# Two-layer adaptive-norm transformer with convolutions, differential attention and squared-ReLU MLP

A Trainium2 kernel in Tile, and a series of changes to it. Each change is traced through the code, then its result is given.

The kernel keeps the activations transposed in eight `xT` tiles of 128 features by 512 tokens, and for each of two layers it runs a mixer (gated convolution, short convolution, differential attention) and an MLP. Every large product splits both operands into a high and a low F32R part and accumulates the passes of `PASSES` in one PSUM bank. The large products are emitted in a straight line; `mm` advances a clock by one step for every 4096 streamed columns, and `run_due` then resumes the generators (`rope`, `softmax`, `attend`, `w_split` and others) whose step has come. The order of this emission sets the order in which tiles of one tag are first written. Tile adds the semaphores and grants the slots: 16 of `qk`, 8 of `cv`, 8 of `o`, 7 of `f`, 5 of `at`, and PSUM banks 3 of `mm`, 2 of `s` and 3 of `t`.

## The inputs

The reference program's inputs, by name, type and shape:

~~~text
x: float32 [1, 512, 1024]
c: float32 [1, 1024]
positions: int32 [1, 512]
w_ada: float32 [2, 1024, 6144]
b_ada: float32 [2, 6144]
norm_mix_g: float32 [2, 1024]
w_in: float32 [2, 1024, 8704]
conv_a_w: float32 [2, 31, 512]
conv_a_b: float32 [2, 512]
ln_a_g: float32 [2, 512]
ln_a_b: float32 [2, 512]
w_a_out: float32 [2, 512, 1024]
conv_b_w: float32 [2, 3, 512]
w_b_out: float32 [2, 512, 1024]
lam_q1: float32 [2, 64]
lam_k1: float32 [2, 64]
lam_q2: float32 [2, 64]
lam_k2: float32 [2, 64]
subln_g: float32 [2, 128]
w_c_out: float32 [2, 1024, 1024]
w_out: float32 [2, 1024, 1024]
norm_mlp_g: float32 [2, 1024]
w_ff1: float32 [2, 1024, 4096]
w_ff2: float32 [2, 4096, 1024]
final_g: float32 [1024]
~~~

## The kernel

This version passes the check below. Parts that the changes do not touch are left out, as marked.

~~~python
import heapq
import math
from contextlib import ExitStack
import concourse.bass as bass
import concourse.tile as tile
from concourse import mybir
from concourse.masks import make_identity
from concourse._compat import with_exitstack
F32 = mybir.dt.float32
F32R = mybir.dt.float32r
I32 = mybir.dt.int32
AF = mybir.ActivationFunctionType
ALU = mybir.AluOpType
AX = mybir.AxisListType
P = 128
D = 1024
S = 512
L = 2
KD = D // P
NTB = S // P
NH = 8
DFF = 4096
CA_K = 31
CB_K = 3
EPS = 1e-6
NEG = -1.0e30
NF = 3
STEP = 4096
WDELAY = 1
LAM = 2
ON_DVE = ((2, 3), (1, 5), (8, 3), (3, 7))
START = (
    "i0 a0 y1 x1 a1 a2 y0 i1 y2 a3 v0 a4 x2 v7 y3 a5 v5 e0 y4 y7 y6 y5 v3 n h2 d0 r0 h0 l2 z "
    "h3 a6 l0 s0 c0 h1 l3 l1 x6 b t0 q0 m0 e1 d1 h4 x4 h7 l4 h6 e2 r1 l6 p2 p3 s1 a7 c1 p0 t1 "
    "p1 q1 r2 h5 d2 h8 m1 h9 s2 c2 l5 p6 h12 p5 h11 l8 l7 t2 e3 p4 d3 p7 h13 q2 m2 r3 l11 l9 "
    "l12 h10 l10 h14 s3 c3 p8 h15 t3 i2 l14 p11 p9 l15 q3 m3 p10 p12 l13 h16 p13 l16 p14 p15"
)
QSTEP, COMB, AWAIT, PWAIT, PERIOD = 2, 2, 3, 4, 9
CPACE, ADA0, ADA1, APACE = 0.71, 2.36, 2.19, 1.62
ADA_BR = 0
FIRST = 2
RWAIT = 2
RDELAY = (0, 1, 1)
CLOSE_MLP = (
    "P1a0 P0a0 P0a1 R0a P2a0 P2a1 R2a P1a1 S2a R1a S1a S0a P0b0 P0b1 C0a X0 V0a R0b P1b0 B0a "
    "P1b1 U3a U0a P2b0 U2a R1b L0a L3a U1a P2b1 U5a L2a L1a X1 F0a0 F1a0 R2b S0b U4a S1b U7a "
    "S2b C0b U6a L5a L4a V0b L6a F2a0 B0b L7a U1b U0b U3b U2b F1a1 L0b L1b L3b U6b F0a1 L2b "
    "U4b F2a1 U5b F0b0 U7b L4b F1b0 L5b L6b L7b F0b1 F2b0 F1b1 X2 F2b1"
)
CLOSE_MIX = (
    "P1a0 P0a0 P0a1 R0a P2a0 P2a1 R2a P1a1 S2a R1a S1a S0a P0b0 P0b1 C0a X0 V0a R0b P1b0 B0a "
    "P1b1 U3a U0a P2b0 U2a R1b L0a L3a U1a P2b1 U5a L2a L1a X1 F0a0 F1a0 R2b S0b U4a S1b U7a "
    "S2b C0b U6a L5a L4a V0b L6a F2a0 B0b L7a U1b U0b U3b U2b F1a1 L0b L1b L3b U6b F0a1 L2b "
    "U4b F2a1 U5b F0b0 U7b L4b F1b0 L5b L6b L7b F0b1 F2b0 F1b1 X2 F2b1"
)
C_BADA, C_NMIX, C_NMLP, C_CAB, C_LNG, C_LNB, C_CBW, C_SUB, C_FG = 0, 48, 56, 64, 68, 72, 76, 88, 89
NROW = 97
SH_M, SC_M, G_M, SH_F, SC_F, G_F = range(6)
@with_exitstack
def kernel_body(
# ... lines 61 to 66 left out
):
    nc = tc.nc
    V, A, T, G = nc.vector, nc.scalar, nc.tensor, nc.gpsimd
    PS = bass.MemoryType.PSUM
    const = ctx.enter_context(tc.tile_pool(name="const", bufs=1))
    xpool = ctx.enter_context(tc.tile_pool(name="xpool", bufs=1))
    slots = ctx.enter_context(tc.tile_pool(name="slots", bufs=1))
    wraw = ctx.enter_context(tc.tile_pool(name="wraw", bufs=2))
    wpool = ctx.enter_context(tc.tile_pool(name="wpool", bufs=3))
    adap = ctx.enter_context(tc.tile_pool(name="adap", bufs=3))
    small = ctx.enter_context(tc.tile_pool(name="small", bufs=4))
    psum = ctx.enter_context(tc.tile_pool(name="psum", bufs=1, space=PS))
    cnt = [0]
    def nm(s):
        cnt[0] += 1
        return f"{s}{cnt[0]}"
    SLOTS = dict(h=16, qk=16, o=8, v=8, at=5, cv=8, f=7)
    def slot(tag, dt=F32, shape=None):
        return slots.tile(shape or [P, S], dt, tag=tag, name=nm(tag), bufs=SLOTS[tag])
    def ftile(dt=F32, shape=None):
        return slot("f", dt, shape)
    def ps_mm():
        return psum.tile([P, S], F32, tag="mm", name=nm("mm"), bufs=3)
    def ps_s():
        return psum.tile([P, S], F32, tag="s", name=nm("s"), bufs=2)
    def ps_t():
        return psum.tile([P, S], F32, tag="t", name=nm("t"), bufs=3)
    def stile(n, dt=F32):
        return small.tile([P, n], dt, tag="st", name=nm("st"), bufs=24)
    tasks = []
    clock = [0, 0, 0]
    def spawn(g, delay=0):
        heapq.heappush(tasks, (clock[0] + delay, clock[1], g))
        clock[1] += 1
    def run_due():
        while tasks and tasks[0][0] <= clock[0]:
            g = heapq.heappop(tasks)[2]
            try:
                d = next(g)
            except StopIteration:
                continue
            spawn(g, max(1, d))
    def step():
        clock[0] += 1
        run_due()
    def mm(ps, lhsT, rhs, start, stop, n):
        T.matmul(ps, lhsT, rhs, start=start, stop=stop)
        clock[2] += n
        if clock[2] >= STEP:
            clock[2] -= STEP
            step()
    def pacer(p):
        left = 0.0
        while True:
            left += p()
            n = int(left)
            left -= n
            yield n
    ident = const.tile([P, P], F32, name="ident")
    make_identity(nc, ident)
    inv1024 = const.tile([P, 1], F32, name="inv1024")
    V.memset(inv1024, 1.0 / D)
    inv512 = const.tile([P, 1], F32, name="inv512")
    V.memset(inv512, 1.0 / 512)
    ones1 = const.tile([P, 1], F32, name="ones1")
    V.memset(ones1, 1.0)
    nhalf = const.tile([P, 4], F32, name="nhalf")
    V.memset(nhalf, -0.5)
    mask = const.tile([P, S], F32, name="mask")
# ... lines 136 to 142 left out
    def params(l, eng=None):
        prm[l] = const.tile([P, NROW], F32, name=f"prm{l}")
# ... lines 145 to 159 left out
        for gi, grp in enumerate(groups):
            c0, n = grp[0][0], sum(g[1] for g in grp)
            prow = ftile(F32, [n, P])
            for r0, m_, src in grp:
                G.dma_start(prow[r0 - c0 : r0 - c0 + m_, :], src)
            yield 15
            pt = ps_t()
            T.transpose(pt[:, :n], prow, ident[:n, :n])
            yield 1
            V.tensor_copy(prm[l][:, c0 : c0 + n], pt[:, :n])
            written.add((l, gi))
            yield 1
        V.tensor_scalar(out=subg[:, l : l + 1], in0=prm[l][:, C_SUB : C_SUB + 1],
                        scalar1=1.0 - lam_init[l], scalar2=None, op0=ALU.mult)
        written.add((l, "sub"))
    def taps(l):
        crow = ftile(F32, [CA_K * 4, P])
        G.dma_start(crow, conv_a_w[l].rearrange("k (a p) -> (k a) p", p=P))
        yield 4
        pt = ps_t()
        T.transpose(pt[:, : CA_K * 4], crow, ident[: CA_K * 4, : CA_K * 4])
        yield 5
        caw[l] = const.tile([P, CA_K * 4], F32, name=f"caw{l}")
        V.tensor_scalar(out=caw[l], in0=pt[:, : CA_K * 4], scalar1=0.5, scalar2=None, op0=ALU.mult)
    lam_init = [0.8 - 0.6 * math.exp(-0.3 * l) for l in range(L)]
    nlam = const.tile([P, 2], F32, name="nlam")
    subg = const.tile([P, 2], F32, name="subg")
    def lambdas():
        lq, lk = slot("at", F32, [1, L, 2, 64]), slot("at", F32, [1, L, 2, 64])
        for j, (a, b) in enumerate(((lam_q1, lam_k1), (lam_q2, lam_k2))):
            G.dma_start(lq[:, :, j, :], a[None, :, :])
            G.dma_start(lk[:, :, j, :], b[None, :, :])
# ... lines 192 to 194 left out
        V.tensor_reduce(out=ls[0:1, :], in_=lq.rearrange("p l j d -> p (l j) d"), op=ALU.add, axis=AX.X)
        ones = ftile(F32, [1, P])
        V.memset(ones, 1.0)
        yield 1
        A.activation(le[0:1, :], ls[0:1, :], AF.Exp)
        yield 1
        for l in range(L):
            V.scalar_tensor_tensor(
                out=ll[0:1, l : l + 1], in0=le[0:1, 2 * l + 1 : 2 * l + 2], scalar=-lam_init[l],
                in1=le[0:1, 2 * l : 2 * l + 1], op0=ALU.add, op1=ALU.subtract)
        yield 2
        pt = ps_t()
        T.matmul(pt[:, 0:2], ones, ll[0:1, :], start=True, stop=True)
        yield 1
        V.tensor_copy(nlam, pt[:, 0:2])
        written.add("lam")
    ada = [const.tile([P, 48], F32, name=f"ada{l}") for l in range(L)]
    gsc = [const.tile([P, 16], F32, name=f"gsc{l}") for l in range(L)]
    cact = const.tile([P, 8], F32, name="cact")
    ada_known = [set() for _ in range(L)]
    def ada_done(l, q, n, sm):
        v = q // 8
        dst = ada[l][:, q : q + n]
        ada_known[l].update(range(q, q + n))
        assert (l, 1 if v == SC_F else 0) in written and (l, 0) in written
        V.tensor_tensor(dst, sm, prm[l][:, C_BADA + q : C_BADA + q + n], op=ALU.add)
        if v in (SC_M, SC_F):
# ... lines 222 to 227 left out
    def ada_product(part, r, k):
        if k == 0:
            V.tensor_scalar(out=part, in0=r, scalar1=cact[:, 0:1], scalar2=None, op0=ALU.mult)
        else:
            V.scalar_tensor_tensor(out=part, in0=r, scalar=cact[:, k : k + 1], in1=part,
                                   op0=ALU.mult, op1=ALU.add)
    def ada_task(vs, pace):
        todo = [(l, v, half, k) for l, v in vs for half in range(2) for k in range(8)]
        raw, fetched = [], [0]
        def fetch():
            if fetched[0] == len(todo):
                return
            l, v, half, k = todo[fetched[0]]
            fetched[0] += 1
            r = adap.tile([P, 512], F32, tag="araw", name=nm("araw"))
            nc.sync.dma_start(r, w_ada[l, k * P : k * P + P, v * D + half * 512 : v * D + half * 512 + 512])
            raw.append(r)
        def total(part, l, q):
            yield 1
            pt = ps_t()
            for j in range(4):
                T.transpose(pt[:, j * P : (j + 1) * P], part[:, j * P : (j + 1) * P], ident)
            fetch()
            yield 1
            sm = stile(4)
            V.tensor_reduce(out=sm, in_=pt.rearrange("p (a b) -> p a b", a=4), op=ALU.add, axis=AX.X)
            ada_done(l, q, 4, sm)
# ... lines 255 to 258 left out
        for l, v, half, k in todo:
            while hold[0] or not raw:
                yield 1
            r = raw.pop(0)
            if k == 0:
                part = r
# ... lines 265 to 267 left out
            if k == 7:
                spawn(total(part, l, v * 8 + half * 4))
            n = next(pc)
            if n:
                yield n
    def wspecs(l):
        s = []
        wi = w_in[l]
        for hp in range(NH // 2):
            s.append(((wi, 2560 + hp * 256, 8), (wi, 3584 + hp * 256, 8)))
            s.append((wi, 4608 + hp * 256, -8))
        for j in range(2):
            s.append((wi, j * 256, 8))
            s.append((wi, 512 + j * 256, 8))
        for j in range(2):
            for base in (1536, 2048, 1024):
                s.append((wi, base + j * 256, 8))
        for br, wb, kk in ((2, w_c_out, 8), (1, w_b_out, 4), (0, w_a_out, 4)):
            for j in range(4):
                s.append(((wi, 5632 + br * 1024 + j * 256, 8), (wb[l], j * 256, kk)))
        for j in range(4):
            s.append((w_out[l], j * 256, 8))
        for ch in range(4):
            last = l == L - 1 and ch == 3
            s += [(w_ff1[l], ch * 1024 + j * 256, 8) for j in range(4)]
            s += [(w_ff2[l][ch * 1024 : (ch + 1) * 1024, :], j * 256, -8 if last else 8) for j in range(4)]
        return s
    specs, chunks = [], []
    for l in range(L):
        for sp in wspecs(l):
            grp = sp if isinstance(sp[0], tuple) else (sp,)
            chunks += [(len(specs) + g, hh) for hh in range(2) for g in range(len(grp))]
            specs += grp
    raws, wready = [], []
    wnext, spare = [0], set()
    def raw_issue():
        if len(raws) < len(specs):
            src, c0, kk = specs[len(raws)]
            raw = wraw.tile([P, 8, 256], F32, tag="raw", name=nm("raw"))
            nc.sync.dma_start(raw[:, : abs(kk), :],
                              src[:, c0 : c0 + 256].rearrange("(k p) e -> p k e", p=P))
            raws.append(raw)
    def w_split(extra=None):
        if wnext[0] >= len(chunks):
            return
        n, hh = chunks[wnext[0]]
        wnext[0] += 1
        raw, kk = raws[n], specs[n][2]
        if kk < 0:
            shape, rs = [P, 4, 256], raw[:, 4 * hh : 4 * hh + 4, :]
            n_k = 4
        else:
            shape, rs = [P, 8, P], raw[:, :kk, hh * P : (hh + 1) * P]
            n_k = kk
        if extra:
            half = [P, n_k // 2] + shape[2:]
            his = [slot(extra, F32R, half) for _ in range(2)]
            parts = [(hf, rs[:, i * half[1] : (i + 1) * half[1], :]) for i, hf in enumerate(his)]
        else:
            hi = wpool.tile(shape, F32R, tag="wh", name=nm("wh"))
            parts = [(hi[:, :n_k, :], rs)]
        for h_, r_ in parts:
            A.copy(h_, r_)
        yield 1
        if extra:
            los = [slot(extra, F32R, half) for _ in range(2)]
        else:
            lo = wpool.tile(shape, F32R, tag="wl", name=nm("wl"))
            los = [lo[:, :n_k, :]]
        for l_, (h_, r_) in zip(los, parts):
            V.tensor_tensor(l_, r_, h_.bitcast(F32), op=ALU.subtract)
        wready.append(([h_[:, k, :] for h_, _ in parts for k in range(n_k // len(parts))],
                       [l_[:, k, :] for l_ in los for k in range(n_k // len(parts))], extra))
        if hh == 1:
            raw_issue()
    def getw():
        return wready.pop(0)
    def release(w, d=WDELAY):
        if w[2] is None or w[2] in spare:
            spawn(w_split(w[2]), d)
    PASSES = ((0, 0), (0, 1), (1, 0))
    def proj(ps, w, act, t0=0, t1=S, k0=0, k1=None):
        kk = len(w[0])
        k1 = kk if k1 is None else k1
        for k in range(k0, k1):
            for i, (a, b) in enumerate(PASSES):
                mm(ps[:, t0:t1], w[a][k], act[k][b][:, t0:t1],
                   k == 0 and i == 0, k == kk - 1 and i == 2, t1 - t0)
    def product(act, evac, *args):
        w = getw()
        pp = ps_mm()
        proj(pp, w, act)
        release(w)
        spawn(evac(pp, *args))
        run_due()
    def rsqrt_small(v, n):
        y = stile(n)
        G.tensor_tensor(y, v[:, :n], nhalf[:, :n], op=ALU.pow)
        return y
    def colsum(tiles, w, t0=0, t1=S):
        n = (t1 - t0) // P
        pt = ps_t()
        for b in range(n):
            for i, tl in enumerate(tiles):
                T.matmul(pt[:, b : b + 1], tl[:, t0 + b * P : t0 + (b + 1) * P], w,
                         start=i == 0, stop=i == len(tiles) - 1)
        return pt
    def bcast(col, n):
        pt = ps_t()
        for b in range(n):
            T.transpose(pt[:, b * P : (b + 1) * P], col[:, b : b + 1].to_broadcast([P, P]), ident)
        return pt
    def rstd(ms, n):
        v = stile(n)
        V.tensor_scalar(out=v, in0=ms[:, :n], scalar1=EPS, scalar2=None, op0=ALU.add)
        return rsqrt_small(v, n)
    def split(src, res, tags=("qk", "qk")):
        hi = slot(tags[0], F32R)
        A.copy(hi, src)
        yield 1
        lo = slot(tags[1], F32R)
        V.tensor_tensor(lo, src, hi.bitcast(F32), op=ALU.subtract)
        res.append((hi, lo))
    xT = [xpool.tile([P, S], F32, name=f"xT{k}") for k in range(KD)]
    def modulate(l, f, rb, hh, ks, t0=0, t1=S):
        sv = (SH_M if f == 0 else SH_F) * 8
        assert all(q + k in ada_known[l] for k in ks for q in (sv, sv + 8))
# ... lines 395 to 409 left out
    def new_h():
        return [(slot("h", F32R), slot("h", F32R)) for _ in range(KD)]
    def resid(e, g, pp, t0=0, t1=S):
        V.scalar_tensor_tensor(out=xT[e][:, t0:t1], in0=pp[:, t0:t1], scalar=g[:, e : e + 1],
                               in1=xT[e][:, t0:t1], op0=ALU.mult, op1=ALU.add)
    def sumsq(e, acc, t0, t1):
        if e == 0:
            A.activation(acc[:, t0:t1], xT[e][:, t0:t1], AF.Square)
            return
        sq = ftile()
        A.activation(sq[:, t0:t1], xT[e][:, t0:t1], AF.Square)
        yield 1
        V.tensor_tensor(acc[:, t0:t1], acc[:, t0:t1], sq[:, t0:t1], op=ALU.add)
    def closing(lg, v, act, l, f, evac):
# ... lines 424 to 427 left out
        def out(pp, e):
            resid(e, g, pp)
            yield 3
            yield from sumsq(e, acc, 0, S)
# ... lines 432 to 444 left out
        def resid_half(i, ab):
            t = t0[ab]
            resid(5 + i, g, pps[i], t, t + 256)
            sq[i, ab] = sumsq(5 + i, acc, t, t + 256)
            next(sq[i, ab])
        def rstd_half(ab):
            col[ab] = rstd(col[ab], 2)
        def high(k, ab):
            t = t0[ab]
            u[k] = ftile()
            V.scalar_tensor_tensor(
                out=u[k][:, :256], in0=xT[k][:, t : t + 256], scalar=gsc[l][:, f * 8 + k : f * 8 + k + 1],
                in1=rb[ab][:, :256], op0=ALU.mult, op1=ALU.mult)
            A.activation(h[k][0][:, t : t + 256], u[k][:, :256], AF.Identity,
                         bias=ada[l][:, sv + k : sv + k + 1])
        def low(k, ab):
            t = t0[ab]
            V.scalar_tensor_tensor(
                out=h[k][1][:, t : t + 256], in0=u.pop(k)[:, :256], scalar=ada[l][:, sv + k : sv + k + 1],
                in1=h[k][0][:, t : t + 256].bitcast(F32), op0=ALU.add, op1=ALU.subtract)
        def follow(i, ab, half):
            if i == len(w1):
                w1.append(getw())
                pp.append(ps_mm() if i == 2 else ps_s())
            proj(pp[i], w1[i], h, t0[ab], t0[ab] + 256, 4 * half, 4 * half + 4)
            if ab == "b" and half:
                release(w1[i])
                spawn(evac(pp[i], i))
                run_due()
        def done(i):
            release(we[i], RDELAY[i])
            if i == 2:
                spare.clear()
            run_due()
        units = dict(
            P=lambda i, ab, half: proj(pps[i], we[i], act, t0[ab], t0[ab] + 256, 4 * half, 4 * half + 4),
            R=resid_half,
            S=lambda i, ab: next(sq[i, ab], None),
            C=lambda i, ab: col.update({ab: colsum([acc], inv1024, t0[ab], t0[ab] + 256)}),
            V=lambda i, ab: rstd_half(ab),
            B=lambda i, ab: rb.update({ab: bcast(col[ab], 2)}),
            U=high, L=low, F=follow, X=done,
# ... lines 487 to 521 left out
    def ending(act):
# ... lines 523 to 526 left out
        def scale0(b, y):
            A.activation(xn[2 * b], xn[2 * b], AF.Copy, scale=y)
            nc.sync.dma_start(o2[b * P : (b + 1) * P, 0:512], xn[2 * b])
        def scale1(b, y):
            V.tensor_scalar(out=xn[2 * b + 1], in0=xn[2 * b + 1], scalar1=y[:, 0:1], scalar2=None,
                            op0=ALU.mult)
            nc.sync.dma_start(o2[b * P : (b + 1) * P, 512:1024], xn[2 * b + 1])
        def last(b, j, pp):
# ... lines 535 to 546 left out
            if j == 3:
                if late:
                    scale1(*late.pop())
                v = stile(1)
                V.scalar_tensor_tensor(out=v, in0=ss[b][:, 3:4], scalar=1.0 / D, in1=pre[b],
# ... lines 552 to 559 left out
        def some(pp, b, half, w):
            for k in range(4):
                for i, (x_, y_) in enumerate(PASSES):
                    mm(pp[:, :256], act[4 * half + k][x_][:, b * P : (b + 1) * P], w[y_][k],
                       half == 0 and k == 0 and i == 0, half == 1 and k == 3 and i == 2, 256)
        def bank():
            nb[0] += 1
            return ps_mm() if nb[0] % 5 < 3 else ps_s()
        for j in range(3):
            w = getw()
# ... lines 570 to 581 left out
            for half in range(2):
                some(pp, b, half, w[half])
            last(b, 3, pp)
    cos_t = const.tile([P, S], F32, name="cos_t")
    sin_t = const.tile([P, S], F32, name="sin_t")
    def rope(pp, res, j):
        t, sw = ftile(), ftile()
        A.copy(t, pp)
        for q in range(4):
            nc.sync.dma_start(sw[32 * q : 32 * q + 32, :], t[32 * (q ^ 1) : 32 * (q ^ 1) + 32, :])
        yield 1
        u = ftile()
        V.tensor_tensor(u, t, cos_t, op=ALU.mult)
        yield 2
        V.tensor_tensor(sw, sw, sin_t, op=ALU.mult)
        V.tensor_tensor(u, u, sw, op=ALU.add)
        yield 1
        d0, d1 = slot("qk", F32R), slot("qk", F32R)
        A.copy(d0, u)
        A.copy(d1[64:, :], u[64:, :])
        yield 1
        if j % 2 == 0:
            lo = slot("qk", F32R)
            V.tensor_tensor(lo, u, d0.bitcast(F32), op=ALU.subtract)
            src = (d0, d1)
        else:
            lo = u.bitcast(F32R)
            V.tensor_tensor(lo, u, d0.bitcast(F32), op=ALU.subtract)
            src = (u, u)
        nc.sync.dma_start(d0[64:, :].bitcast(F32), src[0][:64, :].bitcast(F32))
        nc.sync.dma_start(d1[:64, :].bitcast(F32), src[1][64:, :].bitcast(F32))
        yield RWAIT
        res.append((d0, d1, lo))
    def values(pp, res):
        yield from split(pp, res, ("v", "v"))
    def softmax(l, i, sps, l0, a):
        n = (i + 1) * P
        yield 1
        nb = stile(2)
        p = []
        for cc in range(2):
            pp = slot("cv")
            V.tensor_tensor_reduce(
                out=pp[:, :n], in0=sps[cc][:, :n], in1=mask[:, S - n :], op0=ALU.add,
                op1=ALU.min, scale=-0.125, scalar=3.0e38, accum_out=nb[:, cc : cc + 1])
            p.append(pp)
        yield 1
        s1 = stile(1)
        for cc in range(2):
            A.activation(p[cc][:, :n], p[cc][:, :n], AF.Exp, bias=nb[:, cc : cc + 1],
                         scale=-1.0, accum_out=l0[:, i : i + 1] if cc == 0 else s1)
        yield COMB
        r = stile(1)
        assert "lam" in written
        V.reciprocal(r, s1)
        V.scalar_tensor_tensor(out=r, in0=r, scalar=nlam[:, l : l + 1], in1=l0[:, i : i + 1],
                               op0=ALU.mult, op1=ALU.mult)
        V.scalar_tensor_tensor(out=p[0][:, :n], in0=p[1][:, :n], scalar=r[:, 0:1],
                               in1=p[0][:, :n], op0=ALU.mult, op1=ALU.add)
        a.append(p[0])
    def weights_t(pt, n, hi, lo):
        yield 1
        A.copy(hi[:, :n], pt[:, :n])
        yield 1
        V.tensor_tensor(lo[:, :n], pt[:, :n], hi[:, :n].bitcast(F32), op=ALU.subtract)
    def attend(l, hd, q, k, v, res):
        a = []
        l0 = stile(4)
        for i in range(NTB):
            n = (i + 1) * P
            sps = [ps_s(), ps_s()]
            blk = slice(i * P, (i + 1) * P)
            for cc in range(2):
                r = slice(64 * cc, 64 * cc + 64)
                T.matmul(sps[cc][:, :n], q[cc][:, blk], k[cc][:, :n], start=True, stop=False)
                T.matmul(sps[cc][:, :n], q[2][r, blk], k[cc][r, :n], start=False, stop=True)
            spawn(softmax(l, i, sps, l0, a))
            yield QSTEP
        yield AWAIT
        tiles = [None] * NTB
        for js in ((0,), (1, 3), (2,)):
            pt = ps_t()
            off = 0
            hi, lo = slot("at", F32R) if js[0] < 2 else None, slot("at", F32R)
            w2 = 2 * P
            if js[0] == 2:
                hi, lo = lo[:, :w2], lo[:, w2:]
            for j in js:
                w = S - j * P
                for i in range(j, NTB):
                    T.transpose(pt[:, off + (i - j) * P : off + (i - j + 1) * P],
                                a[i][:, j * P : (j + 1) * P], ident)
                tiles[j] = (hi[:, off : off + w], lo[:, off : off + w])
                off += w
            spawn(weights_t(pt, off, hi, lo))
            yield 1
        yield PWAIT
        po = ps_t()
        for j in range(NTB):
            for i, (x_, y_) in enumerate(PASSES):
                c0 = j % 2 * 256 + hd % 2 * P
                T.matmul(po[:, j * P :], v[j // 2][x_][:, c0 : c0 + P], tiles[j][y_],
                         start=j == 0 and i == 0, stop=j == NTB - 1 and i == 2)
        yield 1
        of = slot("o")
        A.copy(of, po)
        yield 1
        pt = ps_t()
        for b in range(NTB):
            T.transpose(pt[:, b * P : (b + 1) * P], of[:, b * P : (b + 1) * P], ident)
        yield 1
        ss = stile(4)
        for b in range(NTB):
            A.activation(pt[:, b * P : (b + 1) * P], pt[:, b * P : (b + 1) * P], AF.Square,
                         scale=128.0**-0.5, accum_out=ss[:, b : b + 1])
        yield 4
        e = stile(4)
        G.tensor_tensor(e, l0, l0, op=ALU.mult)
        G.tensor_scalar(out=e, in0=e, scalar1=EPS, scalar2=None, op0=ALU.mult)
        G.tensor_tensor(e, e, ss, op=ALU.add)
        y = rsqrt_small(e, 4)
        yield 2
        rb = bcast(y, 4)
        yield 1
        assert (l, "sub") in written
        V.scalar_tensor_tensor(out=of, in0=of, scalar=subg[:, l : l + 1], in1=rb,
                               op0=ALU.mult, op1=ALU.mult)
        res[hd] = of
    def mixer(l, h, qk, nfirst):
        oh = [None] * NH
        oo, glu, cv, yb, ya = [], [], [None] * 4, [], []
        for hp in range(NH // 2):
            if hp:
                qk, nfirst = [], 0
            for j in range(nfirst, 4):
                product(h, rope, qk, j)
            wv = [getw(), getw()]
            v2 = []
            for bb in range(2):
                pp = ps_mm()
                for b in range(2):
                    ts_ = slice((2 * bb + b) * P, (2 * bb + b + 1) * P)
                    for k in range(KD):
                        for i, (x_, y_) in enumerate(PASSES):
                            mm(pp[:, b * 256 : b * 256 + 256], h[k][x_][:, ts_],
                               wv[k // 4][y_][k % 4],
                               k == 0 and i == 0, k == KD - 1 and i == 2, 256)
                spawn(values(pp, v2))
            release(wv[0])
            release(wv[1], WDELAY + 3)
            def pair(hp, qk, v2):
                while len(qk) < 4:
                    yield 1
                if hp == 0 and FIRST:
                    yield FIRST
                spawn(attend(l, 2 * hp, qk[0], qk[1], v2, oh))
                yield PERIOD
                spawn(attend(l, 2 * hp + 1, qk[2], qk[3], v2, oh))
            spawn(pair(hp, qk, v2))
            run_due()
        def heads_split():
            for hd in range(NH):
                while oh[hd] is None:
                    yield 1
                yield from split(oh[hd], oo)
                yield 1
        spawn(heads_split(), 8)
        def conv():
            assert (l, 1) in written
            pc = pacer(lambda: pace["conv"])
            for j in range(4):
                while len(glu) <= j:
                    yield 1
                ac = cv[j] = slot("cv")
                for s in range(CA_K):
                    kk = CA_K - 1 - s
                    wk = caw[l][:, kk * 4 + j : kk * 4 + j + 1]
                    if s == 0:
                        V.tensor_scalar(out=ac, in0=glu[j], scalar1=wk,
# ... lines 761 to 769 left out
        def conv_norm():
            tot = ftile()
            V.tensor_tensor(tot, cv[0], cv[1], op=ALU.add)
            yield 1
# ... lines 774 to 777 left out
            mb = ps_t()
            T.matmul(mb, inv512.to_broadcast([P, P]), tot, start=True, stop=True)
            yield 3
            lacc = ftile()
            for j in range(4):
                V.tensor_tensor(cv[j], cv[j], mb, op=ALU.subtract)
                yield 1
                if j == 0:
# ... lines 786 to 809 left out
            if l == 0:
                pace["ada"] = ADA1
        def keep(pp, res):
            t = ftile()
            A.copy(t, pp)
            res.append(t)
            return
            yield
        def gate_a(pp, p1, i):
            th = slot("v")
            A.activation(th, pp, AF.Tanh, scale=0.5)
            yield 4
            V.scalar_tensor_tensor(out=th, in0=th, scalar=1.0, in1=p1[i],
                                   op0=ALU.add, op1=ALU.mult)
            glu.append(th)
# ... lines 825 to 848 left out
        def short_out(pp, acs, jj):
            V.tensor_tensor(acs[jj], acs[jj], pp, op=ALU.mult)
            yield 2
            yield from split(acs[jj], yb, ("o", "o"))
# ... lines 853 to 863 left out
        def gate(pp, br, e, tg):
            t = slot("at") if br == 0 and e < 5 else ftile()
            A.activation(t, pp, AF.Tanh, scale=0.5)
            tg.append(t)
            return
            yield
        def branch(pp, br, e, tg):
            t = tg[e % 2]
            V.scalar_tensor_tensor(out=t, in0=t, scalar=1.0, in1=pp, op0=ALU.add, op1=ALU.mult)
            if br == 0:
                m.append(t)
            elif br == 1:
                V.tensor_tensor(m[e], m[e], t, op=ALU.add)
            else:
                V.scalar_tensor_tensor(out=m[e], in0=t, scalar=0.5, in1=m[e],
                                       op0=ALU.mult, op1=ALU.add)
                yield 1
                yield from split(m[e], merged)
# ... lines 882 to 892 left out
    def relu2(pp, f, tags):
        r = ftile()
        A.activation(r, pp, AF.Relu)
        A.activation(r, r, AF.Square)
        yield from split(r, f, tags)
    def ff_tags(ch, j):
        return ("qk", "qk") if ch % 2 == 0 else ("o", "o") if j < 4 else ("v", "v")
    def mlp(l, h, f, nfirst):
        g = ada[l][:, G_F * 8 : G_F * 8 + 8]
        def out(pp, e):
            resid(e, g, pp)
            return
            yield
# ... lines 906 to 925 left out
    rc = const.tile([P, 2], F32, name="rc")
# ... lines 927 to 938 left out
    def fetch(v, qt):
        res = []
        for j in range(4):
            r = slot(next(stage), F32, [P, 2, 256])
            nc.sync.dma_start(r, w_ada[0, 256 * j : 256 * j + 256, v * D + qt * 256 : v * D + qt * 256 + 256]
                              .rearrange("(k p) e -> p k e", p=P))
            res.append(r)
        return res
    raws += [wraw.tile([P, 8, 256], F32, tag="raw", name=nm("raw")) for _ in range(2)]
    quarters = []
    for qt in range(4):
        quarters.append((fetch(SC_M, qt), fetch(SH_M, qt)))
        for raw, (src, c0, _) in zip(raws, specs):
            nc.sync.dma_start(raw[:, 2 * qt : 2 * qt + 2, :],
                              src[256 * qt : 256 * qt + 256, c0 : c0 + 256].rearrange("(k p) e -> p k e", p=P))
    pt = ps_t()
    T.transpose(pt[:, :8], crow, ident[:8, :8])
# ... lines 956 to 958 left out
    V.tensor_tensor(cact, ct, pt[:, :8], op=ALU.mult)
    ang, n_ = slot("at"), slot("at")
    C1 = 6.28125
    C2 = 0.0019350051879882812
    C3 = 2.0 * math.pi - C1 - C2
    MAGIC = 12582912.0
    PI = 3.1415925
    def angles():
        V.tensor_copy(ang, posi)
        V.tensor_scalar(out=ang, in0=ang, scalar1=rc[:, 0:1], scalar2=None, op0=ALU.mult)
        yield
        V.tensor_scalar(out=n_, in0=ang, scalar1=1.0 / (2 * math.pi), scalar2=MAGIC,
                        op0=ALU.mult, op1=ALU.add)
        V.tensor_scalar(out=n_, in0=n_, scalar1=-MAGIC, scalar2=None, op0=ALU.add)
        for cc in (C1, C2, C3):
            yield
            V.scalar_tensor_tensor(out=ang, in0=n_, scalar=-cc, in1=ang, op0=ALU.mult, op1=ALU.add)
        yield
        V.tensor_scalar(out=n_, in0=ang, scalar1=0.5 * math.pi, scalar2=-2.0 * math.pi,
                        op0=ALU.is_gt, op1=ALU.mult)
        V.scalar_tensor_tensor(out=n_, in0=ang, scalar=0.5 * math.pi, in1=n_, op0=ALU.add, op1=ALU.add)
        yield
        for t in (ang, n_):
            V.tensor_scalar(out=t, in0=t, scalar1=PI, scalar2=-PI, op0=ALU.min, op1=ALU.max)
        yield
        A.activation(sin_t, ang, AF.Sin, scale=rc[:, 1:2])
        A.activation(cos_t, n_, AF.Sin)
    h = new_h()
    parts = [adap.tile([P, 512], F32, tag="araw", name=nm("part")) for _ in range(2)]
    def part(qt, v):
        return parts[qt % 2][:, v * 256 : v * 256 + 256]
    def partial(qt, vs):
        for k in range(8):
# ... lines 992 to 1002 left out
    def rows_of(qt, v, pt):
        n = 8 - ON_DVE[qt][v]
        for k in range(n):
            T.matmul(pt[:, v * 256 : v * 256 + 256], cact[:, k : k + 1].to_broadcast([P, P]),
                     quarters[qt][v][k // 2][:, k % 2, :], start=k == 0, stop=k == 7)
        if n < 8:
            T.matmul(pt[:, v * 256 : v * 256 + 256], ones1.to_broadcast([P, P]), part(qt, v),
                     start=n == 0, stop=True)
    def turn(row):
        pt = ps_t()
        for a in range(4):
            T.transpose(pt[:, a * P : a * P + P], row[:, a * P : a * P + P], ident)
        return pt
    def quarter_done(qt, pt):
        pv = pt.rearrange("p (a b) -> p a b", a=4)
        ada_done(0, SC_M * 8 + 2 * qt, 2, pv[:, 0:2, 0])
        ada_done(0, SH_M * 8 + 2 * qt, 2, pv[:, 2:4, 0])
    def x_turned(k, eng):
        pt = ps_t()
        for i in range(NTB):
            T.transpose(pt[:, i * P : (i + 1) * P],
                        xin[2 * i + k // 4][:, (k % 4) * P : (k % 4 + 1) * P], ident)
        if eng is A:
            A.copy(xT[k], pt)
        else:
            V.tensor_copy(xT[k], pt)
    ssx = stile(8)
    def square(j):
        sq = ftile()
        A.activation(sq, xin[j], AF.Square, accum_out=ssx[:, j : j + 1])
    def warm(n):
        pt = ps_s()
        for i in range(n):
            T.matmul(pt[:, :P], ident, ident, start=True, stop=True)
    def rms():
        ms = stile(4)
        V.tensor_reduce(out=ms, in_=ssx.rearrange("p (a b) -> p a b", b=2), op=ALU.add, axis=AX.X)
        V.tensor_scalar(out=ms, in0=ms, scalar1=1.0 / D, scalar2=None, op0=ALU.mult)
        box["y0"] = rstd(ms, 4)
    w1, qk, q_rows, q_cols, w_tasks = [], [], {}, {}, []
    first = {}
    box = {}
    ang_task, lam_task = angles(), lambdas()
    w_parts = []
    for i in range(4):
        if i < 3:
            both = [[wpool.tile([P, 8, P], F32R, tag=t, name=nm(t))] for t in ("wh", "wl")]
        else:
            both = [[slot("cv", F32R, [P, 4, P]) for _ in range(2)] for _ in range(2)]
        w_parts.append(both)
        w1.append([[tl[:, k, :] for tl in tiles for k in range(8 // len(tiles))] for tiles in both]
                  + ["cv" if i == 3 else None])
    wnext[0] = 4
    def w_quarter(n, j):
        qt, tiles = n // 4, w_parts[n % 4][j]
        k = 2 * qt % (8 // len(tiles))
        return tiles[2 * qt * len(tiles) // 8][:, k : k + 2, :]
    def raw_quarter(n):
        qt, i = n // 4, n % 4
        return raws[i % 2][:, 2 * qt : 2 * qt + 2, i // 2 * P : i // 2 * P + P]
    def high(n):
        if n == 16:
            w_tasks.append(w_split("cv"))
            next(w_tasks[0])
        else:
            A.copy(w_quarter(n, 0), raw_quarter(n))
    def low(n):
        if n == 16:
            next(w_tasks[0], None)
        else:
            V.tensor_tensor(w_quarter(n, 1), raw_quarter(n), w_quarter(n, 0).bitcast(F32), op=ALU.subtract)
            if n // 4 == 3 and n % 4 > 1:
                raw_issue()
    def first_product(qt, i):
        if qt == 0:
            first[i] = ps_mm() if i in (0, 3) else ps_s()
        if qt == 3 and i == 0:
            clock[2] = 0
            spawn(prm_task, 2)
            spawn(lam_task, LAM)
        proj(first[i], w1[i], h, 0, S, 2 * qt, 2 * qt + 2)
        if qt == 3:
            release(w1[i])
            spawn(rope(first[i], qk, i))
            run_due()
    def rows_scale(qt):
        q_rows[qt] = ps_t()
        rows_of(qt, 0, q_rows[qt])
    def rows_copy(qt):
        row = ftile()
        A.copy(row, q_rows[qt])
        q_rows[qt] = row
    units = dict(
        x=lambda k: x_turned(k, A),
        v=lambda k: x_turned(k, V),
        y=square, n=lambda _: rms(), w=warm,
        i=lambda _: next(prm_task),
        z=lambda _: next(lam_task),
        a=lambda _: next(ang_task, None),
        b=lambda _: box.update(rb=bcast(box["y0"], 4)),
        e=lambda qt: partial(qt, (0,)),
        d=lambda qt: partial(qt, (1,)),
        f=lambda qt: partial(qt, (0, 1)),
        r=rows_scale,
        s=lambda qt: rows_of(qt, 1, q_rows[qt]),
        c=rows_copy,
        t=lambda qt: q_cols.update({qt: turn(q_rows[qt])}),
        q=lambda qt: quarter_done(qt, q_cols[qt]),
        m=lambda qt: modulate(0, 0, box["rb"], h, (2 * qt, 2 * qt + 1)),
        h=high, l=low,
        p=lambda n: first_product(n // 4, n % 4),
    )
    clock[2] = -(1 << 30)
# ... lines 1116 to 1134 left out
_INS = ['x', 'c', 'positions', 'w_ada', 'b_ada', 'norm_mix_g', 'w_in', 'conv_a_w', 'conv_a_b',
        'ln_a_g', 'ln_a_b', 'w_a_out', 'conv_b_w', 'w_b_out', 'lam_q1', 'lam_k1', 'lam_q2',
        'lam_k2', 'subln_g', 'w_c_out', 'w_out', 'norm_mlp_g', 'w_ff1', 'w_ff2', 'final_g']
_OUTS = [((1, 512, 1024), 'float32')]
def kernel(**inputs):
# ... lines 1140 to 1146 left out
    for name in _INS:
        a = _np.ascontiguousarray(inputs[name])
        arrays[f"in_{name}_dram"] = a
        args.append(nc.dram_tensor(f"in_{name}_dram", a.shape, _mybir.dt.from_np(a.dtype), kind="ExternalInput").ap())
    inv_freq = 10000.0 ** (-_np.arange(0, 64, 2, dtype=_np.float64) / 64)
    rope_c = _np.stack([_np.tile(inv_freq, 4), _np.tile(_np.repeat([-1.0, 1.0], 32), 2)], 1).astype(_np.float32)
    arrays["rope_c_dram"] = _np.ascontiguousarray(rope_c)
    args.append(nc.dram_tensor("rope_c_dram", rope_c.shape, _mybir.dt.float32, kind="ExternalInput").ap())
    for i, (shape, dtype) in enumerate(_OUTS):
        dt = _mybir.dt.from_np(_np.dtype(dtype))
        args.append(nc.dram_tensor(f"out_{i}_dram", shape, dt, kind="ExternalOutput").ap())
# ... lines 1158 to 1163 left out
~~~

## The check

Each version is built for the chip and then run in the instruction-level simulator with its race detector on. The run must end, and the outputs must be finite and agree with the reference within bounds. A version can fail by a data race (a PSUM bank conflict among them), a semaphore race, a deadlock, NaN or inf, wrong values, a read of memory that it has not written, or a refusal by the build. The simulator fills memory that was never written with NaN and refuses most reads of bytes that still belong to an earlier tile. Tile gives a tile its slot at its first write; tiles of one tag take their slots in the order in which the code first writes them, while other ready work may be reordered; a deadlock over slots is found when the kernel is built.

## Change 1, to the kernel above

~~~diff
--- before.py
+++ after.py
@@ -601,17 +601,21 @@
         A.copy(d1[64:, :], u[64:, :])
         yield 1
         if j % 2 == 0:
-            lo = slot("qk", F32R)
-            V.tensor_tensor(lo, u, d0.bitcast(F32), op=ALU.subtract)
-            src = (d0, d1)
+            e0, e1 = slot("qk", F32R), slot("qk", F32R)
+            V.tensor_tensor(e0, u, d0.bitcast(F32), op=ALU.subtract)
+            V.tensor_tensor(e1[64:, :], u[64:, :], d1[64:, :].bitcast(F32), op=ALU.subtract)
+            moves = ((d0, d0, d1, d1), (e0, e0, e1, e1))
+            parts = (d0, d1, e0, e1)
         else:
             lo = u.bitcast(F32R)
             V.tensor_tensor(lo, u, d0.bitcast(F32), op=ALU.subtract)
-            src = (u, u)
-        nc.sync.dma_start(d0[64:, :].bitcast(F32), src[0][:64, :].bitcast(F32))
-        nc.sync.dma_start(d1[:64, :].bitcast(F32), src[1][64:, :].bitcast(F32))
+            moves = ((d0, u, d1, u),)
+            parts = (d0, d1)
+        for a0, b0, a1, b1 in moves:
+            nc.sync.dma_start(a0[64:, :].bitcast(F32), b0[:64, :].bitcast(F32))
+            nc.sync.dma_start(a1[:64, :].bitcast(F32), b1[64:, :].bitcast(F32))
         yield RWAIT
-        res.append((d0, d1, lo))
+        res.append(parts)
     def values(pp, res):
         yield from split(pp, res, ("v", "v"))
     def softmax(l, i, sps, l0, a):
@@ -652,9 +656,8 @@
             sps = [ps_s(), ps_s()]
             blk = slice(i * P, (i + 1) * P)
             for cc in range(2):
-                r = slice(64 * cc, 64 * cc + 64)
                 T.matmul(sps[cc][:, :n], q[cc][:, blk], k[cc][:, :n], start=True, stop=False)
-                T.matmul(sps[cc][:, :n], q[2][r, blk], k[cc][r, :n], start=False, stop=True)
+                T.matmul(sps[cc][:, :n], q[2 + cc][:, blk], k[cc][:, :n], start=False, stop=True)
             spawn(softmax(l, i, sps, l0, a))
             yield QSTEP
         yield AWAIT
@@ -710,13 +713,25 @@
     def mixer(l, h, qk, nfirst):
         oh = [None] * NH
         oo, glu, cv, yb, ya = [], [], [None] * 4, [], []
+        pairs = []
+        def heads():
+            for hd in range(NH):
+                while len(pairs) <= hd // 2 or len(pairs[hd // 2][0]) < hd % 2 * 2 + 2:
+                    yield 1
+                if hd == 0 and FIRST:
+                    yield FIRST
+                qk, v2 = pairs[hd // 2]
+                spawn(attend(l, hd, qk[hd % 2 * 2], qk[hd % 2 * 2 + 1], v2, oh))
+                yield PERIOD
+        spawn(heads())
         for hp in range(NH // 2):
             if hp:
                 qk, nfirst = [], 0
+            v2 = []
+            pairs.append((qk, v2))
             for j in range(nfirst, 4):
                 product(h, rope, qk, j)
             wv = [getw(), getw()]
-            v2 = []
             for bb in range(2):
                 pp = ps_mm()
                 for b in range(2):
@@ -729,16 +744,6 @@
                 spawn(values(pp, v2))
             release(wv[0])
             release(wv[1], WDELAY + 3)
-            def pair(hp, qk, v2):
-                while len(qk) < 4:
-                    yield 1
-                if hp == 0 and FIRST:
-                    yield FIRST
-                spawn(attend(l, 2 * hp, qk[0], qk[1], v2, oh))
-                yield PERIOD
-                spawn(attend(l, 2 * hp + 1, qk[2], qk[3], v2, oh))
-            spawn(pair(hp, qk, v2))
-            run_due()
         def heads_split():
             for hd in range(NH):
                 while oh[hd] is None:
~~~

The change gives even-`j` `rope` results two full low tiles, `e0` and `e1`, multiplies them over all 128 rows in `attend`, and replaces `pair` with one `heads` task per mixer. Two things are to be checked: whether the 16 `qk` slots cover the extra tile per query in first-write order, and whether `attend` finds `v2` filled when it forms `po`, though `heads` may start before the values.

`mm` steps the clock every 4096 columns: a product takes three steps, the values of a pair six. `rope` writes `d0` and `d1` four steps after its product, `e0` and `e1` after five, and appends after seven. A pair that starts at step B thus writes two `qk` tiles at each of B+7, 8, 10, 13, 14 and 16. With the first ropes at c to c+3, head h starts at c+10+9h and pair 1 at c+9. The heads of a later pair start at B+19 and B+28 and read `q` and `k` last six steps on. At B+32 the second head's 6 tiles and the next pair's 10 fill 16 of 16; at B+34 `attend`, queued a step before `rope`, makes its last read first.

`attend` holds the list `v2` itself and forms `po` 8+3+3+4 = 18 steps after its start, hence 25 or more after its pair's second product. Two products and the values end 12 steps after that product, and `split` appends at most two steps later, as nothing calls `run_due` after the second `spawn(values(pp, v2))` until the next step. Both entries stand in `v2`.

Verdict: it passes the check.

Result: the version passed the check.

## Change 2, on top of change 1

~~~diff
--- before.py
+++ after.py
@@ -39,7 +39,7 @@
 CPACE, ADA0, ADA1, APACE = 0.71, 2.36, 2.19, 1.62
 ADA_BR = 0
 FIRST = 2
-RWAIT = 2
+RWAIT = 3
 RDELAY = (0, 1, 1)
 CLOSE_MLP = (
     "P1a0 P0a0 P0a1 R0a P2a0 P2a1 R2a P1a1 S2a R1a S1a S0a P0b0 P0b1 C0a X0 V0a R0b P1b0 B0a "
@@ -292,10 +292,12 @@
             s += [(w_ff1[l], ch * 1024 + j * 256, 8) for j in range(4)]
             s += [(w_ff2[l][ch * 1024 : (ch + 1) * 1024, :], j * 256, -8 if last else 8) for j in range(4)]
         return s
-    specs, chunks = [], []
+    specs, chunks, turned = [], [], set()
     for l in range(L):
         for sp in wspecs(l):
             grp = sp if isinstance(sp[0], tuple) else (sp,)
+            if len(grp) > 1 and grp[0][1] in range(2560, 3584):
+                turned.update(range(len(specs), len(specs) + 2))
             chunks += [(len(specs) + g, hh) for hh in range(2) for g in range(len(grp))]
             specs += grp
     raws, wready = [], []
@@ -307,6 +309,18 @@
             nc.sync.dma_start(raw[:, : abs(kk), :],
                               src[:, c0 : c0 + 256].rearrange("(k p) e -> p k e", p=P))
             raws.append(raw)
+    def by_half(w):
+        v = w.rearrange("p k (c s f) -> p k s c f", c=2, s=2)
+        return [v[:, :, i] for i in range(2)]
+    def by_part(w):
+        v = w.rearrange("p k (s c f) -> p k s c f", c=2, s=2)
+        return [v[:, :, i] for i in range(2)]
+    def turn_high(hi, raw):
+        for a, b in zip(by_part(hi), by_half(raw)):
+            A.copy(a, b)
+    def turn_low(lo, raw, hi):
+        for a, b, c_ in zip(by_part(lo), by_half(raw), by_part(hi.bitcast(F32))):
+            V.tensor_tensor(a, b, c_, op=ALU.subtract)
     def w_split(extra=None):
         if wnext[0] >= len(chunks):
             return
@@ -326,8 +340,12 @@
         else:
             hi = wpool.tile(shape, F32R, tag="wh", name=nm("wh"))
             parts = [(hi[:, :n_k, :], rs)]
+        turn = kk > 0 and n in turned
         for h_, r_ in parts:
-            A.copy(h_, r_)
+            if turn:
+                turn_high(h_, r_)
+            else:
+                A.copy(h_, r_)
         yield 1
         if extra:
             los = [slot(extra, F32R, half) for _ in range(2)]
@@ -335,7 +353,10 @@
             lo = wpool.tile(shape, F32R, tag="wl", name=nm("wl"))
             los = [lo[:, :n_k, :]]
         for l_, (h_, r_) in zip(los, parts):
-            V.tensor_tensor(l_, r_, h_.bitcast(F32), op=ALU.subtract)
+            if turn:
+                turn_low(l_, r_, h_)
+            else:
+                V.tensor_tensor(l_, r_, h_.bitcast(F32), op=ALU.subtract)
         wready.append(([h_[:, k, :] for h_, _ in parts for k in range(n_k // len(parts))],
                        [l_[:, k, :] for l_ in los for k in range(n_k // len(parts))], extra))
         if hh == 1:
@@ -585,20 +606,17 @@
     cos_t = const.tile([P, S], F32, name="cos_t")
     sin_t = const.tile([P, S], F32, name="sin_t")
     def rope(pp, res, j):
-        t, sw = ftile(), ftile()
-        A.copy(t, pp)
-        for q in range(4):
-            nc.sync.dma_start(sw[32 * q : 32 * q + 32, :], t[32 * (q ^ 1) : 32 * (q ^ 1) + 32, :])
-        yield 1
-        u = ftile()
-        V.tensor_tensor(u, t, cos_t, op=ALU.mult)
-        yield 2
+        sw, u = ftile(), ftile()
+        A.copy(sw[:64, :], pp[64:, :])
+        A.copy(sw[64:, :], pp[:64, :])
+        V.tensor_tensor(u, pp, cos_t, op=ALU.mult)
+        yield 1
         V.tensor_tensor(sw, sw, sin_t, op=ALU.mult)
         V.tensor_tensor(u, u, sw, op=ALU.add)
         yield 1
         d0, d1 = slot("qk", F32R), slot("qk", F32R)
         A.copy(d0, u)
-        A.copy(d1[64:, :], u[64:, :])
+        A.copy(d1, u)
         yield 1
         if j % 2 == 0:
             e0, e1 = slot("qk", F32R), slot("qk", F32R)
@@ -986,6 +1004,8 @@
         for t in (ang, n_):
             V.tensor_scalar(out=t, in0=t, scalar1=PI, scalar2=-PI, op0=ALU.min, op1=ALU.max)
         yield
+        V.memset(rc[:64, 1:2], -1.0)
+        V.memset(rc[64:, 1:2], 1.0)
         A.activation(sin_t, ang, AF.Sin, scale=rc[:, 1:2])
         A.activation(cos_t, n_, AF.Sin)
     h = new_h()
@@ -1070,12 +1090,12 @@
             w_tasks.append(w_split("cv"))
             next(w_tasks[0])
         else:
-            A.copy(w_quarter(n, 0), raw_quarter(n))
+            turn_high(w_quarter(n, 0), raw_quarter(n))
     def low(n):
         if n == 16:
             next(w_tasks[0], None)
         else:
-            V.tensor_tensor(w_quarter(n, 1), raw_quarter(n), w_quarter(n, 0).bitcast(F32), op=ALU.subtract)
+            turn_low(w_quarter(n, 1), raw_quarter(n), w_quarter(n, 0))
             if n // 4 == 3 and n % 4 > 1:
                 raw_issue()
     def first_product(qt, i):
~~~

The change permutes query and key weight columns so the rotary halves fill 64 partitions each, and replaces `rope`'s swap DMAs with two copies from `pp`. Two things are to be checked: whether the 64-row blocks that `moves` copies within `d0`, `d1`, `e0` and `e1` each hold exactly one score component, and whether `turn_high` and `turn_low` permute every query and key chunk alike.

`by_half` reads a chunk's 128 columns as component, half, 32 features, and `by_part` writes them as half, component, feature. Rows 0-31 of `pp` are then component 0 half 0, rows 32-63 component 1 half 0, rows 64-95 component 0 half 1, rows 96-127 component 1 half 1. The two copies into `sw` and the signs in `rc` suit this order. `moves`, however, still copies rows `[:64]` into `[64:]` of `d0` and `e0`, and `[64:]` into `[:64]` of `d1` and `e1`. A query's `d0` then holds the first halves of both components twice, and a key's `d0` holds the high and low parts of those same rows. The `cc` = 0 matmuls sum the first halves of both components, the `cc` = 1 matmuls the second halves.

`turned` takes both specs of every group whose first column lies in 2560 to 3583, `w_split` tests it per chunk, and `high` and `low` turn all n below 16. Queries and keys are permuted alike.

Neither score is a component's score, both softmaxes are wrong by whole terms, and the output has wrong values.

Verdict: it gives wrong values.

Result: the version gave wrong values.

~~~text
output 0 (1, 512, 1024): relative error 9.457e-01 (under 2e-2 is asked for); farthest at (0, 181, 767): 79.31388854980469 for -137.65811157226562
~~~

## Change 3, on top of change 1

~~~diff
--- before.py
+++ after.py
@@ -744,6 +744,16 @@
                 spawn(values(pp, v2))
             release(wv[0])
             release(wv[1], WDELAY + 3)
+            def pair(hp, qk, v2):
+                while len(qk) < 4:
+                    yield 1
+                if hp == 0 and FIRST:
+                    yield FIRST
+                spawn(attend(l, 2 * hp, qk[0], qk[1], v2, oh))
+                yield PERIOD
+                spawn(attend(l, 2 * hp + 1, qk[2], qk[3], v2, oh))
+            spawn(pair(hp, qk, v2))
+            run_due()
         def heads_split():
             for hd in range(NH):
                 while oh[hd] is None:
~~~

The change puts the `pair` task back into `mixer` beside `heads`, so both spawn `attend` for every head. Two things are to be checked: whether the `at` slots and `t` banks can be granted in first-write order with the resulting overlap of `attend` tasks, and whether `oh[hd]` holds a complete and equal result whichever `attend` sets it before `heads_split` reads it.

`attend` first takes `at` tiles and `t` banks 8+3 = 11 steps or more after its start, and sets `oh[hd]` after 28; both tasks pass the same `qk` and `v2`, so the two results would be equal. Neither place is reached.

The first ropes append at c+7 to c+10. `heads` sees two entries at c+8 and starts head 0 at c+10; `pair`, spawned at c+9, needs four and starts head 0 again at c+12. A `softmax` writes two `cv` tiles one step after its scores and frees `p[1]` three steps later. At c+15 the first `attend` holds 1+2+2 tiles and the second 2; the second's block 1 takes the eighth, and its `p[1]` needs a ninth of 8.

V waits there. Every held `p[1]` is freed by V work of c+16 or later, behind it in the order that `manual_schedule` fixes on VectorE. Every `p[0]` needs transposes after block 3. The stalled write keeps its `sps[1]` bank, so the first `attend`'s block 3 gets one `s` bank of its two and T waits too. The circle is closed.

Verdict: it deadlocks.

Result: the version deadlocked.

~~~text
DeadlockException: Deadlock detected!
Tile cv218_1013 (needed by I-1014, InstCustomDveAnt from kernel.py::628) is waiting for a slot of tag 'cv' of pool 'slots' (bufs=8); all of that tag's slots are held by cv181_895, cv194_942, cv195_944, cv197_947, cv198_949, cv214_1006, cv215_1008, cv217_1011.
Tile s223_1032 (needed by I-1035, InstMatmult from kernel.py::659) is waiting for a slot of tag 's' of pool 'psum' (bufs=2); all of that tag's slots are held by s205_974, s222_1031.
If the tiles on a line above must be live at the same time, raise bufs= for their tag or give some of them another tag.
  line 1173, in kernel: with _tile.TileContext(nc) as tc:
~~~
